# A change to a kernel

A Trainium2 kernel in raw Bass. Each change is traced through the code before it is run; then its result is given, and at the end why.

## The inputs

From the reference program:

~~~python
D_MODEL = 2048
BATCH = 1
SEQ = 256
DEPTH = 1
MIX_WIDTH = D_MODEL
MLA_WIDTH = D_MODEL // 2
HGRN_WIDTH = MIX_WIDTH - MLA_WIDTH
MLA_HEADS = 8
MLA_V_DIM = MLA_WIDTH // MLA_HEADS
MLA_NOPE_DIM = 128
MLA_ROPE_DIM = 64
MLA_Q_RANK = D_MODEL // 4
MLA_KV_RANK = D_MODEL // 8
ROPE_BASE = 10000.0
Q_BLOCK = 128
HGRN_HEADS = 8
HGRN_KEY_DIM = 128
HGRN_VAL_DIM = HGRN_WIDTH // HGRN_HEADS
HGRN_QK_WIDTH = HGRN_HEADS * HGRN_KEY_DIM
HGRN_CHUNK = 64
D_FF = 4 * D_MODEL
NORM_EPS = 1e-6
N_MOD = 6
IN_WIDTH = MLA_Q_RANK + MLA_KV_RANK + MLA_ROPE_DIM + 3 * HGRN_QK_WIDTH + 2 * HGRN_WIDTH
GRID_W = 64
WIN_R = 8
WIN_C = 16
ATTN_HEADS = 8
HEAD_DIM = 128
D_ATTN = ATTN_HEADS * HEAD_DIM
D_CONV = D_MODEL // 2
CONV_WIDTH = 31
CONV_PAD = CONV_WIDTH // 2
D_FF_2 = -(-8 * D_MODEL // (3 * 256)) * 256
EPS = 1e-6
IN_SPLITS = [D_ATTN, D_ATTN, D_ATTN, D_CONV, D_CONV, D_MODEL, D_MODEL]
N_IN = sum(IN_SPLITS)
_drawn_inputs = setup_inputs
def setup_inputs(seed=0):
    out = dict(first_inputs(seed))
    for name, value in second_inputs(seed + 1).items():
        if name != "x":
            out[name + "_2"] = value
    return out
def setup_inputs(seed=0):
    import zlib
    import numpy as np
    out = dict(_drawn_inputs(seed))
    spreads = {}
    factors = {'post_mix_g': 2.77,
     'pre_mlp_g': 2.831,
     'post_mlp_g': 2.819,
     'q_norm_g': 8.0,
     'kv_norm_g': 5.683,
     'hgrn_norm_g': 12.739,
     'hgrn_lb_logits_fwd': 3.093,
     'hgrn_lb_logits_bwd': 3.414,
     'rpb_2': 2.677,
     'conv_ln_b_2': 3.74,
     'b_dw_2': 2.782}
    for name, (base, spread) in spreads.items():
        noise = np.random.default_rng([zlib.crc32(name.encode()), seed]).standard_normal(out[name].shape)
        drawn = base * np.exp(spread * noise) if base else spread * noise
        out[name] = __import__('jax').numpy.asarray(drawn.astype(out[name].dtype))
    for name, factor in factors.items():
        out[name] = (out[name] * factor).astype(out[name].dtype)
    return out
~~~

## The kernel

This version passes the check below. Parts that the changes do not touch are left out, as marked.

~~~python
from contextlib import ExitStack
import numpy as np
import concourse.bass as bass
from concourse import mybir
F32 = mybir.dt.float32
F32R = mybir.dt.float32r
I32 = mybir.dt.int32
U8 = mybir.dt.uint8
ALU = mybir.AluOpType
ACT = mybir.ActivationFunctionType
AX = mybir.AxisListType
P = 128
T = 256
D = 2048
DT = D // P
HEADS = 8
KT = 4
CW = 256
NK = 2
NW = 512
SLOTS = 4
MW = 1024
PAIRS = 1, 2, 2, 2, 1
BLOCKS = len(PAIRS)
FIRST_PAIR = [sum(PAIRS[:b]) for b in range(BLOCKS)]
WIDTH = [2 * P * n for n in PAIRS]
PIECE_ROWS = [4 // n for n in PAIRS]
PIECES = [DT // r for r in PIECE_ROWS]
PIECE_OF = [(b, p) for b in range(BLOCKS) for p in range(PIECES[b])]
FIRST_PIECE = [sum(PIECES[:b]) for b in range(BLOCKS)]
SHIFT_OPS = [sum(PIECE_ROWS[b] for b, _ in PIECE_OF[:n]) for n in range(len(PIECE_OF) + 1)]
OPENING_GROUPS = 2 * DT // 8
MOD_SLOTS = 4
# ... lines 34 to 36 left out
EPS = 1e-6
Q_RANK, KV_RANK, ROPE = 512, 256, 64
D_FF, D_FF2 = 8192, 5632
N_MOD = 6
MLA_SCALE = 192 ** -0.5
NA_SCALE = 128 ** -0.5
GRID_W, WIN_C, WIN_R, GRID_ROWS = 64, 16, 8, 4
RPB_H, RPB_W = 2 * WIN_R - 1, 2 * WIN_C - 1
TAPS = 31
PAD = TAPS // 2
LEVELS = [1, 2, 4, 8, 16, 32, 64]
NARROW = 5
# ... lines 49 to 52 left out
VECTORS = [("c", 16), ("b_mod", 96), ("pre_mix_g", 16), ("post_mix_g", 16), ("pre_mlp_g", 16),
# ... lines 54 to 56 left out
           ("conv_ln_g_2", 8), ("conv_ln_b_2", 8), ("w_dw_2", 8 * TAPS)]
COLUMN, _at = {}, 0
for _name, _rows in VECTORS:
# ... lines 60 to 66 stand in the diff
C_STRIPS = C_HEAD + STRIP + 1
C_COLS = C_STRIPS + 1
def constants():
    c = np.zeros((P, C_COLS), np.float32)
    c[:, C_IDENT:C_IDENT + P] = np.eye(P)
    half = ROPE // 2
    for first in (0, ROPE):
# ... lines 74 to 86 left out
    masks = np.zeros((P, 2, NARROW, STRIP // 2), np.int32)
# ... lines 88 to 95 left out
LATENT_ORDER = 2, 6, 0, 4, 1, 5, 3
# ... lines 97 to 103 stand in the diff
FIRST_LO = {1: (6, 7), 2: (6, 7), 3: (6, 7), 4: (3, 3)}
ROPE_AT = (0, 0), (0, 3), (1, 3)
FIRST_CHUNK = 12
class Packed:
    def __init__(self, source, panels, width=CW, col0=0, row_tiles=DT, depth=KT):
        self.source, self.panels, self.width, self.col0 = source, panels, width, col0
        self.row_tiles, self.depth = row_tiles, min(depth, row_tiles)
        self.n_chunks = row_tiles // self.depth
    def lay_out(self, w):
        cut = w[0, :, self.col0:self.col0 + self.panels * self.width]
        tiles = cut.reshape(self.n_chunks, self.depth, P, self.panels, self.width)
# ... lines 115 to 141 left out
    pieces = []
    for block, p in PIECE_OF:
# ... lines 144 to 150 left out
    def __init__(self, packed, w, act, row_tile=0, row_tiles=DT, panel0=0, tiles=(0, P), out=None,
                 kind="plain", tmp=None):
        self.packed, self.w, self.act, self.row_tile, self.row_tiles = packed, w, act, row_tile, row_tiles
        self.panel0, self.width, self.tiles, self.out, self.kind = panel0, packed.width, tiles, out, kind
        self.tmp = tmp
        self.by_token = kind.startswith("tokens")
        assert packed.depth == min(NK if self.by_token else KT, row_tiles) and row_tile % packed.depth == 0
        self.chunks = [(k, packed.depth) for k in range(0, row_tiles, packed.depth)]
# ... lines 159 to 161 left out
    def __init__(self, name, iters, body, side=(), outer=False):
        self.name, self.iters, self.body, self.side = name, iters, body, list(side)
        self.chunks = [(b, k0, kn) for b, (lin, _, _) in enumerate(body) for k0, kn in lin.chunks]
        if outer:
            self.chunks.sort(key=lambda c: c[1])
        self.n_chunks = len(self.chunks)
        self.n_panels = len(body)
        self.slot_uses = [sum(j % SLOTS == s for j in range(self.n_chunks)) for s in range(SLOTS)]
# ... lines 170 to 172 left out
    pieces = 0
    for ph in phases:
        ph.piece0 = pieces
# ... lines 176 to 178 left out
    chunks, uses, panels, extras, halves = 0, list(uses), 0, 0, 0
    last = [None] * SLOTS
    for ph in phases:
        ph.chunk0, ph.use0, ph.panel0, ph.extra0, ph.half0 = chunks, list(uses), panels, extras, halves
        ph.last_before = list(last)
        for s in range(SLOTS):
            uses[s] += ph.slot_uses[s] * ph.iters
        ph.n_extra = sum(EXTRA[lin.kind] for lin, _, _ in ph.body)
# ... lines 187 to 197 left out
def build(nc, d, out):
    ctx = ExitStack()
    with ctx:
        at = [-(-nc.sbuf_base // 32) * 32]
        SBUF_END = nc.sbuf_usable_end
        def place(name, shape, dt, offset=None):
            size = int(np.prod(shape[1:])) * {F32: 4, F32R: 4, I32: 4, U8: 1}[dt]
            size = -(-size // 32) * 32
            if offset is None:
                offset = at[0]
                at[0] += size
            assert offset + size <= SBUF_END, (name, offset, size)
            return nc.alloc_sbuf_tensor_at(name, shape, dt, offset=offset)
        def sem(name):
            return ctx.enter_context(nc.semaphore(name))
# ... lines 213 to 217 left out
        x_at = at[0]
        x_tok = place("x_tok", [P, 2, D], F32)
        acts_at = at[0]
        acts = place("acts", [P, DT, 2, T], F32R)
        big = at[0]
        at[0] += BIG_BYTES
        half_sum = place("half_sum", [P, 2, 2, T], F32)
        cols = place("cols", [P, N_COLUMNS], F32)
        consts = place("consts", [P, C_COLS], F32)
        masks = place("masks", [P, 2, NARROW, STRIP // 2], U8)
        ones = place("ones", [P, P], F32)
        silu_c = place("silu_c", [P, 2 * DT], F32)
        mods = place("mods", [P, N_MOD * DT], F32)
        gains = place("gains", [P, DT], F32)
        lb = place("lb", [P, 4, HEADS], F32)
        ring = place("ring", [P, 4, T], F32)
# ... lines 234 to 239 stand in the diff
        y_sums = place("y_sums", [P, 2, D // NW], F32)
        x_sums = place("x_sums", [P, 2, D // NW], F32)
        y_root = place("y_root", [P, 2], F32)
        mean_x = place("mean_x", [P, 2], F32)
        parts = place("parts", [P, 2, 2, D // NW], F32)
        whole = place("whole", [P, 2, 2], F32)
        x_root = place("x_root", [P, 2], F32)
        y_before = place("y_before", [P, 2], F32)
# ... lines 248 to 256 stand in the diff
        mod_w = place("mod_w", [P, MOD_SLOTS, MW], F32, big + 72 * size_tile)
        scale_rows = mod_acc[:, 1, 0:NW]
# ... lines 259 to 264 stand in the diff
        hf = place("hf", [P, HEADS, T], F32, x_at + 8 * size_tile)
        a_off = place("a_off", [P, 2, HEADS, P], F32, x_at + 8 * size_tile)
# ... lines 267 to 303 left out
        bias = place("bias", [P, 2, HEADS, GRID_ROWS, GRID_W], F32, big + 72 * size_tile)
# ... lines 305 to 384 left out
        scale_used, shift_used, gains_ready = sem("scale_used"), sem("shift_used"), sem("gains_ready")
# ... lines 386 to 416 left out
        def opening_slot(n, section):
            slot = 2 * (n % 2) + 1 - section
            return (mod_more, slot, more_landed[slot]) if n % 4 >= 2 else (mod_w, slot, mod_landed[slot])
# ... lines 420 to 440 left out
            def __init__(self, sem_, base=0):
                self.sem, self.base = sem_, base
# ... lines 443 to 447 left out
        def count(name, steps):
            if name not in shared:
                shared[name] = [sem(name), 0]
            c = Count(*shared[name])
            shared[name][1] += steps
            return c
        class Split:
            def __init__(self, src, tiles, dst):
                self.src, self.tiles, self.dst = src, tiles, dst
                self.hi = count("split_hi", tiles // 2)
                self.lo = count("split_lo", tiles // 2)
        class Attention:
            def __init__(self, v_tok, prob, prob_t, dst, scale, bias=None, lag=1, paired=False):
                self.dst, self.paired = dst, paired
                self.steps = UNITS + lag + 2 if paired else ATT_STEPS
                self.lag, self.depth = lag, prob.shape[1]
                self.v_tok, self.prob, self.prob_t = v_tok, prob, prob_t
                self.scale, self.bias = scale, bias
                self.scores = count("att_scores", UNITS)
                self.biased = count("att_biased", UNITS if bias is not None else 0)
                self.maxed = count("att_maxed", 2 * UNITS)
                self.exped = count("att_exped", UNITS)
                self.inverted = count("att_inverted", UNITS)
                self.normed = count("att_normed", UNITS)
                self.turned = count("att_turned", UNITS)
                self.moved = count("att_moved", UNITS)
                self.out = count("att_out", HEADS)
                self.hi = count("att_hi", HEADS)
                self.lo = count("att_lo", HEADS)
# ... lines 477 to 497 left out
        class Tokens:
            def __init__(self, y, row, gain=None, partial=False, row_landed=None, stream=True, expand=False):
                self.y, self.row, self.gain, self.partial, self.stream = y, row, gain, partial, stream
                self.expand = expand
                self.row_mm = count("row_mm", 1 if row_landed is None else 0)
                self.row_moved = count("row_moved", 4 if row_landed is None else 0)
                self.row_ready = self.row_moved(4) if row_landed is None else (row_landed, 16)
                self.first_half = count("first_half", 1)
                self.half_added = count("y_half_added", 1 if partial else 0)
                self.squared = count("y_squared", 8)
                self.weighed = count("y_weighed", 5 if partial else 4)
                self.stat = count("y_stat", 5)
                self.added = count("x_added", 8)
                self.crossed = count("y_crossed", 8 if expand else 0)
                self.power = count("w_squared", 8 if expand else 0)
        class Turn:
            def __init__(self, xh, gain, shift=None, parked=None, halves=2, of=None):
                self.xh, self.gain, self.shift, self.parked, self.of = xh, gain, shift, parked, of
                self.squared = count("x_squared", 8 if halves == 1 else 0)
                self.stat = count("x_stat", 3 * halves)
                self.scaled = count("xh_scaled", 0 if of is not None else 2 if halves == 1 else 8)
                self.turned = count("xh_turned", DT)
                self.ring = count("h_ring", DT if shift else 0)
# ... lines 521 to 527 stand in the diff
        o_2 = Tokens(y_2, row_2, partial=True, row_landed=row_2_landed)
        t_3 = Turn(x_tok, column("mix_pre_g_2", 0, DT), halves=1, of=o_2)
        att2 = Attention(v2_tok, prob2, prob2_t, heads_2, NA_SCALE, bias, lag=2)
# ... lines 531 to 549 left out
            return o.added((ADDED if o.expand else ADDED_LATE).index((half, quarter)) + 1)
# ... lines 551 to 561 stand in the diff
        diag_mm, diag_moved = map(sem, ("diag_mm", "diag_moved"))
        ho_stat, ln_stat = Count(sem("ho_stat")), Count(sem("ln_stat"))
        level_mm, level_selected, level_updated, level_placed, off_mm, off_moved = map(
# ... lines 565 to 578 left out
        gate_ready, out_stored = map(sem, ("gate_ready", "out_stored"))
        bias_rows, raw_rows = (t[:].rearrange("p s h i c -> p (s h i c)").rearrange("p (g n c) -> p g n c", n=8, c=GRID_W)
                               for t in (bias, bias_raw))
        block = ctx.enter_context(nc.Block())
        @block.sync
        def _(sp):
            def load_x():
                for half in range(2):
                    sp.dma_start(x_tok[:, half, :], d["x"][0, half * P:(half + 1) * P, :]).then_inc(x_loads, 16)
# ... lines 588 to 597 left out
            def chunk(ph, it, j, first):
# ... lines 599 to 601 left out
                if free is not None:
                    sp.wait_ge(lo_ready, free)
                slot = j % SLOTS
                to = wide[0][:, slot, 0:kn, 0:lin_.width] if lin_.by_token else w_raw[:, slot, 0:kn, 0:lin_.width]
                sp.dma_start(to, lin_.rows(p0 + it * stride, k0).rearrange("p (k n) -> p k n", k=kn)
                             ).then_inc(landed[slot], 16)
# ... lines 608 to 611 left out
            def side(ph, it, n, section, r, i):
                slot = (ph.piece0 + n) % MOD_SLOTS
                if ph.piece0 + n >= MOD_SLOTS:
                    sp.wait_ge(side_products, piece_seq(ph, it, n) - (MOD_SLOTS - 1))
                else:
                    last_use = len(PIECE_OF) - 4 + slot // 2
                    if slot % 2 == 0:
                        sp.wait_ge(scale_used, last_use + 1)
                    else:
                        sp.wait_ge(shift_used, SHIFT_OPS[last_use + 1])
# ... lines 622 to 632 stand in the diff
                    for piece in early_pieces(ph, j):
                        side(ph, 0, *piece)
                    if ph.name == "w_oa" and j == 12:
                        sp.wait_ge(ho_mm, HEADS)
# ... lines 637 to 643 left out
            for g in range(8):
                half, quarter = divmod(g, 4)
                cut = slice(quarter * NW, (quarter + 1) * NW)
                sp.wait_ge(*o_4.added(g + 1))
                sp.dma_start(out[0, half * P:(half + 1) * P, cut], y_4[:, half, cut]).then_inc(out_stored, 16)
# ... lines 649 to 658 stand in the diff
                lin_, p0, _ = ph.body[b]
# ... lines 660 to 669 left out
            for k in range(DT):
                if k >= 4:
                    pool.wait_ge(*t_2.lo(k - 3))
                pool.wait_ge(*t_2.hi(k + 1))
                pool.tensor_scalar(ring[:, k % 4, :], acts[:, k, 0, :].bitcast(F32), tile[:, c0 + k:c0 + k + 1], None,
                                   ALU.subtract).then_inc(t_2.ring.sem, 1)
# ... lines 676 to 696 left out
        def _(pe):
# ... lines 698 to 833 left out
            def beside(ph, j, first):
# ... lines 835 to 875 left out
                if ph.name == "up_0" and first and j < 2:
                    turn(turns[ph.name], range(4 * j + 8, 4 * j + 12))
# ... lines 878 to 888 stand in the diff
                    mm = pe.matmul(ps[i * STRIP:(i + 1) * STRIP, 4, :], ones[:, 0:STRIP],
# ... lines 890 to 896 left out
            def keep_warm(bank, n):
                for _ in range(n):
# ... lines 899 to 918 stand in the diff
                if block:
# ... lines 920 to 925 left out
                for i in range(tiles):
                    mm = pe.matmul(ps[:, 7, i:i + 1], scale_rows[:, i * P:(i + 1) * P],
                                   consts[:, C_STRIPS:C_STRIPS + 1], start=False, stop=True, skip_group_check=True)
                if block == BLOCKS - 1:
# ... lines 930 to 969 stand in the diff
                        kept = BLOCK_CHUNKS[block - 2] - len(INSIDE[block - 1]) if block >= 2 else 0
# ... lines 971 to 982 left out
            def turn_latent():
# ... lines 984 to 986 left out
                for k in range(7):
                    for half in range(2):
                        src = q_tok[:, half, k * P:(k + 1) * P] if k < 4 else \
# ... lines 990 to 1148 left out
        def _(act):
# ... lines 1150 to 1246 left out
            def latent_scale():
                act.wait_ge(lat_stat, 4)
                for b, (tok, rank) in enumerate(((q_tok, Q_RANK), (kv_tok, KV_RANK))):
                    for half in range(2):
                        act.activation(tok[:, half, 0:rank], tok[:, half, 0:rank], ACT.Identity,
                                       scale=lat_root[:, b, half:half + 1]).then_inc(lat_scaled, 1)
            def latent_high():
                act.wait_ge(lat_turned, 1)
                for k in LATENT_ORDER:
                    src = ps[:, k % 4, k // 4 * T:(k // 4 + 1) * T]
                    if k == 6:
                        act.copy(kr, src).then_inc(kr_moved, 1)
                    else:
                        act.activation(lat[:, k, 0, :], src, ACT.Identity, scale=latent_gain(k)).then_inc(lat_hi, 1)
            def keep_rows(n):
                act.wait_ge(rows_summed, n)
                act.wait_ge(mod_mm, OPENING_GROUPS + 2 * (n - 1))
                act.copy(mod_rows[:, :], ps[:, 4, :]).then_inc(rows_kept, 1)
            def keep_row(o):
                for i in range(4):
                    act.wait_ge(*o.row_mm(1))
                    act.copy(o.row[:, i * NW:(i + 1) * NW], ps[:, 4 + i, :]).then_inc(o.row_moved.sem, 1)
            def pieces():
# ... lines 1270 to 1282 stand in the diff
                if o.expand:
                    act.wait_ge(*o.power(7 if half else 6))
                if o.partial:
# ... lines 1286 to 1289 left out
                    src = o.y[:, half, b * NW:(b + 1) * NW]
                else:
# ... lines 1292 to 1295 left out
                    src = ps[:, 2 * bank_pair(ph, b) + half, :]
                act.activation(square, src, ACT.Square,
                               accum_out=y_sums[:, half, b:b + 1]).then_inc(o.squared.sem, 1)
            def scale_half(o, t, half, quarter):
                act.wait_ge(*t.stat(3 * half + 3))
                act.wait_ge(*added_at(o, half, quarter))
                cut = slice(quarter * NW, (quarter + 1) * NW)
                act.activation(t.xh[:, half, cut], x_tok[:, half, cut], ACT.Identity,
                               scale=x_root[:, half:half + 1]).then_inc(t.scaled.sem, 1)
# ... lines 1305 to 1330 left out
            def root(ap, stat, half=0):
                act.wait_ge(*stat(3 * half + 1))
                act.activation(ap, ap, ACT.Sqrt).then_inc(stat.sem, 1)
# ... lines 1334 to 1357 left out
            def beside(ph, it, j, first):
# ... lines 1359 to 1396 left out
                if ph.name == "att_o":
                    if 2 <= j <= 5:
                        for k in (2 * j - 4, 2 * j - 3):
                            act.wait_ge(ln_center, k + 1)
                            act.activation(cb[:, k, :], zc[:, k, :], ACT.Square).then_inc(ln_sq, 1)
# ... lines 1402 to 1407 left out
                    if j in (12, 13):
                        for k in range(4 * j - 48, 4 * j - 44):
                            act.wait_ge(ln_norm, k + 1)
                            act.activation(cb[:, k, :], zc[:, k, :], ACT.Sigmoid,
                                           bias=column("conv_ln_b_2", k)).then_inc(ln_sig, 1)
# ... lines 1413 to 1417 left out
                if ph.name == "conv_o" and j in (5, 7, 9, 11):
                    act.wait_ge(extra, ph.extra0 + j - 3)
# ... lines 1420 to 1465 stand in the diff
                    act.wait_ge(opening_mm, block)
                act.copy(scale_rows[:, 0:WIDTH[block]], ps[:, 6, 0:WIDTH[block]]).then_inc(row_out, 1)
# ... lines 1468 to 1534 left out
            def load_root():
                act.activation(spare[:, 1:2], spare[:, 0:1], ACT.Sqrt)
# ... lines 1537 to 1597 left out
        def _(dve):
# ... lines 1599 to 1682 left out
                w = cols[:, bass.ds(tile + (COLUMN["w_dw_2"] + tap * HEADS), 1)]
# ... lines 1684 to 1749 left out
            def token_evict(ph, b):
# ... lines 1751 to 1765 left out
                else:
# ... lines 1767 to 1770 left out
                    dve.wait_ge(*o.squared(2 * b + 1))
# ... lines 1772 to 1777 left out
            def weigh(o, b):
# ... lines 1779 to 1784 left out
                else:
                    to = o.y[:, :, cut]
                    dve.wait_ge(*o.squared(2 * b + 2))
                dve.tensor_tensor(to, o.y[:, :, cut],
                                  o.row[:, cut].rearrange("p (o n) -> p o n", o=1).to_broadcast([P, 2, NW]),
                                  ALU.mult).then_inc(o.weighed.sem, 1)
# ... lines 1791 to 1797 stand in the diff
                dve.scalar_tensor_tensor(o.row[:, min(b, 2) * NW:(min(b, 2) + 1) * NW], weighed(o, half, b), 2.0 / D, x_tok[:, half, b * NW:(b + 1) * NW], ALU.mult,
                                         ALU.mult, accum_out=parts[:, half, 0, b:b + 1]).then_inc(o.crossed.sem, 1)
            def stream_root(o, t, half):
# ... lines 1801 to 1808 left out
                dve.tensor_scalar(x_root[:, half:half + 1], mean_x[:, half:half + 1], 0.0, EPS, ALU.max,
                                  ALU.add).then_inc(t.stat.sem, 1)
            def inverse_root(sums, ap, stat, squared):
                dve.wait_ge(*squared(8))
                link(dve.tensor_reduce(mean_x[:, :], sums[:, :, :], AX.X, ALU.add))
                link(dve.tensor_scalar(mean_x[:, :], mean_x[:, :], 1.0 / D, None, ALU.mult))
                dve.tensor_scalar(ap, mean_x[:, :], EPS, None, ALU.add).then_inc(stat.sem, 1)
                invert_root(ap, stat)
            def output_sums(o):
                dve.wait_ge(*o.squared(6))
# ... lines 1819 to 2041 left out
            def take_mods(before, bank):
                dve.wait_ge(mod_mm, before + 2)
                at_ = 8 * before
                turned = ps[:, bank, :].rearrange("p (i j s) -> p j i s", j=STRIPS, s=STRIP)[:, :, :, 0]
                to, less = (c.rearrange("p (j i) -> p j i", j=STRIPS)
                            for c in (mods[:, at_:at_ + DT], column("b_mod", at_, DT)))
                dve.tensor_tensor(to, turned, less, ALU.add).then_inc(mods_done, 2)
                dve.wait_ge(mods_done, before + 2)
# ... lines 2050 to 2059 stand in the diff
                        take_block(block - 1)
                    if block == 1:
# ... lines 2062 to 2064 left out
                    for p in range(n):
                        if (block, p) == (1, APPLIED_BEHIND):
                            apply_block(0)
# ... lines 2068 to 2077 stand in the diff
                                if at_piece == p:
                                    remainder(phases[0], 0, 3 * FIRST_PAIR[block - 1] + c)
                        if 0 < block < BLOCKS:
                            for c, at_piece in enumerate(FIRST_LO[block]):
                                if at_piece == p:
                                    remainder(phases[0], 0, 3 * FIRST_PAIR[block] + c)
# ... lines 2084 to 2091 stand in the diff
                tile, slot, arrived = opening_slot(n, 0)
                dve.wait_ge(arrived, 16 * (n // 4 + 1))
# ... lines 2094 to 2105 left out
            def take_block(block):
                t0, tiles = 2 * FIRST_PAIR[block], 2 * PAIRS[block]
# ... lines 2108 to 2122 left out
                dve.scalar_tensor_tensor(gains[:, k], mods[:, DT + t0:DT + t0 + tiles], 1.0,
                                         column("pre_mix_g", t0, tiles), ALU.add, ALU.mult).then_inc(gains_ready, 1)
                dve.wait_ge(gains_ready, block + 1)
# ... lines 2126 to 2143 stand in the diff
                        dve.tensor_tensor(lb[:, 2 * i, :], column(name, 0, HEADS), column(name, HEADS, HEADS),
                                          ALU.subtract).then_inc(lb_diff, 1)
# ... lines 2146 to 2214 left out
            def level_update(step):
# ... lines 2216 to 2218 left out
                late, early = 1 - way, way
# ... lines 2220 to 2232 left out
            def rope_angles(part):
                c1 = 6.28125
                c2 = float(np.float32(np.floor((TWO_PI - c1) * 2 ** 21) / 2 ** 21))
                c3 = TWO_PI - c1 - c2
                magic = 12582912.0
                if part == 0:
                    dve.wait_ge(pos_landed, 16)
                    link(dve.tensor_copy(ang[:, 1, :], pos_i[:, :]))
                    link(dve.tensor_scalar(ang[:, 1, :], ang[:, 1, :], consts[:, C_FREQ:C_FREQ + 1], None, ALU.mult))
                    link(dve.tensor_copy(ang[:, 0, :], ang[:, 1, :]))
                    return
# ... lines 2244 to 2253 left out
            def rope(i):
# ... lines 2255 to 2260 left out
                turned = ps[:, 4 + i, 0:n * T].rearrange("p (h t) -> p h t", t=T)
                sin, cos = (cos_sin[:, k:k + 1, :].to_broadcast([P, n, T]) for k in (1, 0))
                dve.tensor_tensor(rot[:, 0:n, :], turned, sin, ALU.mult).then_inc(rot_done, 1)
# ... lines 2264 to 2297 left out
def follow_stream(eng, phases, split, evict, hooks, beside, opening=None, boundary=None, boundaries=()):
# ... lines 2299 to 2326 left out
    before = None
    for ph, after in zip(phases, [*phases[1:], None]):
# ... lines 2329 to 2332 left out
                run(ph, it, False, (ph, it - 1, last, False), after)
# ... lines 2334 to 2354 stand in the diff
def kernel(**inputs):
    import concourse.bacc as bacc
# ... lines 2357 to 2365 stand in the diff
    apart = {"w_uq": w_uq, "w_ukv": heads.transpose(0, 1, 3, 2, 4).reshape(1, KV_RANK, -1)}
# ... lines 2367 to 2376 left out
~~~

## The check

Each version is built for the chip and then run in the instruction-level simulator with its race detector on. The run must end, and the outputs must be finite and agree with the reference within bounds. A version can fail by a data race, a semaphore race, a deadlock, NaN or inf, wrong values, a read of memory that it has not written, or a refusal by the build. The simulator fills memory that was never written with NaN and refuses most reads of bytes that still belong to an earlier tile.

## Change 1, to the kernel above

~~~diff
--- before.py
+++ after.py
@@ -60,7 +60,6 @@
     COLUMN[_name] = _at
     _at += _rows
 N_COLUMNS = _at
-V_TILES = -(-N_COLUMNS // P)
 C_IDENT, C_RT, C_WIN, C_FREQ, C_HEAD = 0, 128, 256, 320, 321
 STRIP = 32
 STRIPS = P // STRIP
@@ -97,7 +96,7 @@
 LATENT_ROUNDED = {2: 1, 0: 3, 4: 3, 1: 5, 5: 5, 3: 6}
 BLOCK_CHUNKS = [3 * n for n in PAIRS]
 KEPT = 2
-EARLY_TURNS = 2
+WARM_BEHIND = 2
 APPLIED_BEHIND = 2
 INSIDE = {1: (2, 4, 7), 2: (1, 2, 4, 6, 7), 3: (1, 2, 4, 6, 7), 4: (1, 2, 3, 3)}
 LATER_LO = {1: (3, 5), 2: (0, 1, 3, 5), 3: (0, 1, 3, 5), 4: (0, 1, 3, 3), 5: (0,)}
@@ -234,6 +233,7 @@
         rstd = place("rstd", [P, T], F32)
         small = place("small", [P, 16, 4], F32)
         spare = place("spare", [P, 2], F32)
+        eps = place("eps", [P, 1], F32)
         square = ring[:, 0:2, :].rearrange("p k t -> p (k t)")
         gate_col = place("gate_col", [P, DT], F32)
         lat_root = place("lat_root", [P, 2, 2], F32)
@@ -248,9 +248,7 @@
         size_tile = T * 4
         ps = ctx.enter_context(nc.psum_tensor("ps", [P, 8, 512], F32))
         ident = consts[:, C_IDENT:C_IDENT + P]
-        v_rows = place("v_rows", [P, V_TILES, P], F32, big + 2 * D * 4)
-        masks_i = place("masks_i", [P, NARROW * STRIP], I32, big + (2 * D + V_TILES * P) * 4)
-        x_diag = place("x_diag", [P, 2, P], F32, big + 24 * size_tile)
+        masks_i = place("masks_i", [P, NARROW * STRIP], I32, big + 2 * D * 4)
         x_turned = place("x_turned", [P, DT, T], F32, big + 48 * size_tile)
         mod_acc_2 = place("mod_acc_2", [P, 2, MW], F32, big + 48 * size_tile)
         mod_acc = place("mod_acc", [P, 2, MW], F32, big + 64 * size_tile)
@@ -259,6 +257,7 @@
         mod_more = place("mod_more", [P, MOD_SLOTS, MW], F32, big)
         tmp_up = place("tmp_up", [P, 2, 2, T], F32, big + 88 * size_tile)
         lat = place("lat", [P, 6, 2, T], F32R, x_at)
+        x_squares = place("x_squares", [P, DT, T], F32, x_at)
         a_diag = place("a_diag", [P, HEADS, 2, P], F32, x_at)
         a_units = a_diag[:].rearrange("p h s t -> p (h s) t")
         a_near = square.rearrange("p (u t) -> p u t", t=STRIP)
@@ -521,7 +520,7 @@
                 self.hi = count("h_high", DT)
                 self.lo = count("h_low", DT)
         row_3_landed, row_4_landed = sem("row_3_landed"), sem("row_4_landed")
-        t_1 = Turn(x_tok, gains, (mods, 0), x_turned, 1)
+        opening_ring, opening_hi, opening_lo = map(sem, ("opening_ring", "opening_hi", "opening_lo"))
         att1 = Attention(v1_tok, prob1, prob1_t, att_out, MLA_SCALE, lag=3, paired=True)
         o_1 = Tokens(y_1, row_1, gate_col, True, expand=True)
         t_2 = Turn(xh_1, gains, (mods, 3 * DT))
@@ -551,11 +550,12 @@
         def streamed(t, half, quarter):
             return t.scaled(2 * quarter + half + 1) if t.of is None else added_at(t.of, half, quarter)
         dve_chain = sem("dve_chain")
-        loads = sem("loads")
-        const_set, cols_turned, cols_moved, x_parked = map(
-            sem, ("const_set", "cols_turned", "cols_moved", "x_parked"))
+        const_set, cols_landed, consts_landed, masks_landed = map(
+            sem, ("const_set", "cols_landed", "consts_landed", "masks_landed"))
+        x_turned_landed = [sem(f"x_turned_landed{q}") for q in range(4)]
+        xt_squared, xt_folded, xt_summed, xt_root, xt_scaled = map(
+            sem, ("xt_squared", "xt_folded", "xt_summed", "xt_root", "xt_scaled"))
         x_loads = sem("x_loads")
-        late_loads = sem("late_loads")
         c_sig, c_silu = map(sem, ("c_sig", "c_silu"))
         lb_diff, lb_sig, f_sig, lb_done, f_done, k_done, ksum_done, q_done = map(
             sem, ("lb_diff", "lb_sig", "f_sig", "lb_done", "f_done", "k_done", "ksum_done", "q_done"))
@@ -622,11 +622,14 @@
                 col = (section - 2) * D + i * MW
                 sp.dma_start(mod_w[:, slot, :], w_mod[bass.ds(it * (2 * P) + r * P, P), col:col + MW]
                              ).then_inc(mod_landed[slot], 16)
-            for n, (block, p) in enumerate(PIECE_OF):
+            def load_turned_x():
+                for q in range(4):
+                    sp.dma_start(x_turned[:, 4 * q:4 * q + 4, :].rearrange("p k t -> p (k t)"),
+                                 d["x_turned"][:, 4 * q * T:4 * (q + 1) * T]).then_inc(x_turned_landed[q], 16)
+            load_turned_x()
+            for block, p in PIECE_OF:
                 opening_piece(block, p, 1)
                 opening_piece(block, p, 0)
-                if n == 0:
-                    load_x()
             for ph in phases[1:]:
                 for j in range(ph.n_chunks):
                     chunk(ph, 0, j, True)
@@ -649,10 +652,8 @@
             sp.wait_ge(out_stored, 8 * 16)
         @block.gpsimd
         def _(pool):
-            pool.dma_start(masks_i[:, :], d["masks"]).then_inc(late_loads, 16)
-            for dst, src in vector_loads(d, v_rows, early=False):
-                pool.dma_start(dst, src).then_inc(late_loads, 16)
             pool.dma_start(pos_i[:, :], d["positions"][0:1, :].to_broadcast([P, T])).then_inc(pos_landed, 16)
+            pool.dma_start(masks_i[:, :], d["masks"]).then_inc(masks_landed, 16)
             ph = phases[0]
             for j in range(ph.n_chunks):
                 b, k0, kn = ph.chunks[j]
@@ -878,11 +879,6 @@
                 if ph.name == "att_o" and j == 5:
                     pe.wait_ge(ln_fold, 2)
                     pe.matmul(ps[:, 5, 0:T], ones[:, :], folded[:, 1, :], start=True, stop=True).then_inc(ln_mm, 1)
-            def turn_vectors(tiles):
-                for t in tiles:
-                    rows = min(P, N_COLUMNS - t * P)
-                    pe.transpose(ps[:, 4 + t // 4, (t % 4) * P:(t % 4) * P + rows], v_rows[0:rows, t, :],
-                                 consts[0:rows, C_IDENT:C_IDENT + rows]).then_inc(cols_turned, 1)
             def sum_rows(acc):
                 sums = acc[:].rearrange("p g n -> p (g n)")
                 for i in range(STRIPS):
@@ -899,20 +895,25 @@
                     pe.matmul(ps[:, bank, 128:384], ident, consts[:, C_IDENT:C_IDENT + 2 * P], start=True, stop=True,
                               skip_group_check=True)
             def scale_piece(block, p):
-                n = FIRST_PIECE[block] + p
                 w, rows = WIDTH[block], PIECE_ROWS[block]
-                tile, slot, arrived = opening_slot(n, 1)
-                pe.wait_ge(arrived, 16 * (n // 4 + 1))
-                if p == 0 and block:
+                together = STRIPS // rows
+                if p % together < together - 1:
+                    return
+                first = p - together + 1
+                if first == 0 and block:
                     pe.wait_ge(row_out, block)
-                for k in range(rows):
-                    turn, strip = divmod(rows * p + k, STRIPS)
-                    c = DT + rows * p + k
+                for at_piece in range(first, p + 1):
+                    n = FIRST_PIECE[block] + at_piece
+                    pe.wait_ge(opening_slot(n, 1)[2], 16 * (n // 4 + 1))
+                for strip in range(STRIPS):
+                    tile, slot, _ = opening_slot(FIRST_PIECE[block] + first + strip // rows, 1)
+                    k = strip % rows
+                    c = DT + rows * first + strip
                     mm = pe.matmul(ps[strip * STRIP:(strip + 1) * STRIP, 6, 0:w],
                                    silu_c[:, c:c + 1].to_broadcast([P, STRIP]),
-                                   tile[:, slot, k * w:(k + 1) * w], start=turn == 0,
-                                   stop=turn == DT // STRIPS - 1, skip_group_check=True)
-                mm.then_inc(scale_used, 1)
+                                   tile[:, slot, k * w:(k + 1) * w], start=first == 0,
+                                   stop=rows * first == DT - STRIPS, skip_group_check=True)
+                mm.then_inc(scale_used, together)
             def block_columns(block):
                 tiles = 2 * PAIRS[block]
                 pe.wait_ge(shift_used, SHIFT_OPS[FIRST_PIECE[block] + PIECES[block]])
@@ -930,40 +931,27 @@
                     mm.then_inc(mod_mm, OPENING_GROUPS)
                 else:
                     mm.then_inc(opening_mm, 1)
-            def turn_x(half):
-                pe.wait_ge(*t_1.scaled(2))
-                for quarter in range(4):
-                    if half:
-                        pe.wait_ge(x_parked, quarter + 1)
-                    for i in range(4):
-                        k = 4 * quarter + i
-                        mm = pe.matmul(ps[:, quarter, i * P:(i + 1) * P], t_1.xh[:, half, k * P:(k + 1) * P],
-                                       x_diag[:, half, :], start=True, stop=True)
-                    mm.then_inc(t_1.turned.sem, 2)
+            def sum_squares():
+                pe.wait_ge(xt_folded, 4)
+                for k in range(2):
+                    mm = pe.matmul(ps[:, 3, 0:T], ones[:, :], x_squares[:, k, :], start=k == 0, stop=k == 1)
+                mm.then_inc(xt_summed, 1)
             def opening_chunk(block, c):
                 ph, j = phases[0], 3 * FIRST_PAIR[block] + c
-                pe.wait_ge(*t_1.lo(ph.chunks[j][1] + 2))
-                if j == 0:
-                    pe.wait_ge(x_parked, 8)
-                if j < 3:
-                    pe.wait_ge(cols_moved, V_TILES)
+                pe.wait_ge(opening_lo, ph.chunks[j][1] + 2)
                 token_chunk(ph, j)
             def start():
-                pe.wait_ge(loads, 16 * N_EARLY)
-                turn_vectors([0])
-                pe.wait_ge(const_set, 2)
-                pe.wait_ge(cols_moved, 1)
+                pe.wait_ge(consts_landed, 16)
+                pe.wait_ge(const_set, 3)
                 pe.wait_ge(c_silu, 1)
                 for p in range(PIECES[0]):
                     scale_piece(0, p)
-                    if p == 1:
-                        pe.wait_ge(late_loads, 16 * N_LATE)
-                        turn_vectors(range(1, V_TILES))
-                    if p == EARLY_TURNS:
-                        turn_x(0)
+                    if p == 0:
+                        sum_squares()
+                    if p == WARM_BEHIND:
+                        keep_warm(7, 3)
                 keep_warm(7, 4)
                 block_columns(0)
-                turn_x(1)
                 for block in range(1, BLOCKS):
                     n = PIECES[block]
                     for p in range(n):
@@ -1270,13 +1258,6 @@
                 for i in range(8):
                     quarter, half = divmod(i, 2)
                     yield i, half, slice(quarter * NW, (quarter + 1) * NW)
-            def turn_norm(t):
-                for i, half, cut in pieces():
-                    if i:
-                        act.wait_ge(*t.squared(i))
-                    act.activation(square, x_tok[:, half, cut], ACT.Square,
-                                   accum_out=x_sums[:, half, i // 2:i // 2 + 1]).then_inc(t.squared.sem, 1)
-                root(x_root[:, :], t.stat)
             def square_last(o, ph, half):
                 b = ph.n_panels - 1
                 act.wait_ge(*o.squared(2 * b + half))
@@ -1420,46 +1401,36 @@
                     split_tiles(s_merged, j - 5, j - 3)
                 if ph.name == "in_qk" and first and j == 4:
                     act.activation(cb[:, 4:8, :], cb[:, 4:8, :], ACT.Sigmoid).then_inc(cb_sig, 1)
-            def move_vectors(tiles):
-                for t in tiles:
-                    rows = min(P, N_COLUMNS - t * P)
-                    act.wait_ge(cols_turned, tiles[-1] + 1)
-                    act.copy(cols[:, t * P:t * P + rows],
-                             ps[:, 4 + t // 4, (t % 4) * P:(t % 4) * P + rows]).then_inc(cols_moved, 1)
             def start():
-                for dst, src in vector_loads(d, v_rows, early=True):
-                    act.dma_start(dst, src).then_inc(loads, 16)
-                act.dma_start(consts[:, :], d["consts"]).then_inc(loads, 16)
-                move_vectors([0])
-                act.wait_ge(cols_moved, 1)
+                act.dma_start(cols[:, :], d["columns"]).then_inc(cols_landed, 16)
+                act.dma_start(consts[:, :], d["consts"]).then_inc(consts_landed, 16)
+                act.wait_ge(cols_landed, 16)
                 act.activation(silu_c[:, 0:DT], column("c", 0, DT), ACT.Sigmoid).then_inc(c_sig, 1)
-                act.wait_ge(x_loads, 32)
-                turn_norm(t_1)
-                move_vectors(range(1, V_TILES))
-                park_x(0)
+                for q in range(4):
+                    act.wait_ge(x_turned_landed[q], 16)
+                    act.activation(x_squares[:, 4 * q:4 * q + 4, :], x_turned[:, 4 * q:4 * q + 4, :],
+                                   ACT.Square).then_inc(xt_squared, 1)
+                act.wait_ge(const_set, 3)
+                load_root()
+                act.wait_ge(xt_summed, 1)
+                act.activation(rstd[:, :], ps[:, 3, 0:T], ACT.Sqrt, scale=1.0 / D, bias=eps[:, :]).then_inc(xt_root, 1)
                 scale_row(0)
                 round_chunk(phases[0], 0, 0, True)
-                park_x(1)
-                act.wait_ge(x_parked, 8)
                 for block in range(BLOCKS):
                     if block:
                         for c in range(KEPT):
                             round_chunk(phases[0], 0, 3 * FIRST_PAIR[block] + c, True)
                         scale_row(block)
+                    act.wait_ge(xt_scaled, block + 1)
                     act.wait_ge(gains_ready, block + 1)
                     for k in range(2 * FIRST_PAIR[block], 2 * (FIRST_PAIR[block] + PAIRS[block])):
                         act.activation(acts[:, k, 0, :], x_turned[:, k, :], ACT.Identity, scale=gains[:, k:k + 1],
-                                       bias=mods[:, k:k + 1]).then_inc(t_1.hi.sem, 1)
+                                       bias=mods[:, k:k + 1]).then_inc(opening_hi, 1)
                     for c in range(KEPT if block else 1, BLOCK_CHUNKS[block]):
                         round_chunk(phases[0], 0, 3 * FIRST_PAIR[block] + c, True)
                     if block == ROPE_AT[-1][0]:
                         act.wait_ge(angles, 2)
                         act.activation(cos_sin[:, :, :], ang[:, 0:2, :], ACT.Sin).then_inc(sines, 1)
-            def park_x(half):
-                for quarter in range(4):
-                    act.wait_ge(*t_1.turned(8 * half + 2 * quarter + 2))
-                    act.copy(x_turned[:, 4 * quarter:4 * quarter + 4, half * P:(half + 1) * P],
-                             ps[:, quarter, :].rearrange("p (i t) -> p i t", i=4)).then_inc(x_parked, 1)
             def scale_row(block):
                 act.wait_ge(scale_used, FIRST_PIECE[block] + PIECES[block])
                 if block:
@@ -1791,7 +1762,7 @@
             def cross(o, b, half):
                 last = b == D // NW - 1
                 if o is o_1 and b == 0 and half == 0:
-                    dve.wait_ge(x_loads, 64)
+                    dve.wait_ge(x_loads, 32)
                 if 2 * b + half:
                     dve.wait_ge(*o.crossed(2 * b + half))
                 dve.wait_ge(*o.weighed(4 + half if last else b + 1))
@@ -2050,10 +2021,13 @@
             def start():
                 dve.memset(spare[:, :], 1.0).then_inc(const_set, 1)
                 dve.memset(ones[:, :], 1.0).then_inc(const_set, 1)
+                dve.memset(eps[:, :], EPS).then_inc(const_set, 1)
+                dve.wait_ge(cols_landed, 16)
                 dve.wait_ge(c_sig, 1)
                 dve.tensor_tensor(silu_c[:, DT:2 * DT], silu_c[:, 0:DT], column("c", 0, DT),
                                   ALU.mult).then_inc(c_silu, 1)
                 dve.wait_ge(c_silu, 1)
+                fold_squares()
                 for block in range(BLOCKS + 1):
                     n = PIECES[block] if block < BLOCKS else 1
                     if block:
@@ -2068,10 +2042,11 @@
                         if block < BLOCKS:
                             shift_piece(block, p)
                         if (block, p) == (0, 1):
-                            inverse_root(x_sums, x_root[:, :], t_1.stat, t_1.squared)
-                            for half in range(2):
-                                dve.tensor_scalar(x_diag[:, half, :], ident, x_root[:, half:half + 1], None,
-                                                  ALU.mult).then_inc(t_1.scaled.sem, 1)
+                            dve.wait_ge(xt_root, 1)
+                            dve.reciprocal(rstd[:, :], rstd[:, :]).then_inc(xt_root, 1)
+                            dve.wait_ge(xt_root, 2)
+                        if block < BLOCKS and p == (1 if block == 0 else 0):
+                            scale_x(block)
                         if block:
                             done = BLOCK_CHUNKS[block - 1] - len(LATER_LO[block])
                             for c, at_piece in enumerate(LATER_LO[block], done):
@@ -2084,8 +2059,25 @@
                         if (block, p) in ROPE_AT:
                             rope_angles(ROPE_AT.index((block, p)))
                         if (block, p) == (1, 4):
-                            dve.wait_ge(late_loads, 16 * N_LATE)
+                            dve.wait_ge(masks_landed, 16)
                             link(dve.tensor_copy(masks[:].rearrange("p a l t -> p (a l t)"), masks_i[:, :]))
+            def fold_squares():
+                dve.wait_ge(xt_squared, 2)
+                dve.tensor_tensor(x_squares[:, 0:4, :], x_squares[:, 0:4, :], x_squares[:, 4:8, :],
+                                  ALU.add).then_inc(xt_folded, 1)
+                dve.wait_ge(xt_squared, 4)
+                dve.tensor_tensor(x_squares[:, 8:12, :], x_squares[:, 8:12, :], x_squares[:, 12:16, :],
+                                  ALU.add).then_inc(xt_folded, 1)
+                dve.wait_ge(xt_folded, 2)
+                dve.tensor_tensor(x_squares[:, 0:4, :], x_squares[:, 0:4, :], x_squares[:, 8:12, :],
+                                  ALU.add).then_inc(xt_folded, 1)
+                dve.wait_ge(xt_folded, 3)
+                dve.tensor_tensor(x_squares[:, 0:2, :], x_squares[:, 0:2, :], x_squares[:, 2:4, :],
+                                  ALU.add).then_inc(xt_folded, 1)
+            def scale_x(block):
+                k = slice(2 * FIRST_PAIR[block], 2 * (FIRST_PAIR[block] + PAIRS[block]))
+                root = rstd[:].rearrange("p (o t) -> p o t", o=1).to_broadcast([P, 2 * PAIRS[block], T])
+                dve.tensor_tensor(x_turned[:, k, :], x_turned[:, k, :], root, ALU.mult).then_inc(xt_scaled, 1)
             def shift_piece(block, p):
                 n = FIRST_PIECE[block] + p
                 width, rows = WIDTH[block], PIECE_ROWS[block]
@@ -2126,18 +2118,17 @@
             def apply_block(block):
                 t0 = 2 * FIRST_PAIR[block]
                 tiles = range(t0, t0 + 2 * PAIRS[block])
-                if block == 0:
-                    dve.wait_ge(x_parked, 5)
-                else:
-                    dve.wait_ge(*t_1.lo(t0))
+                dve.wait_ge(xt_scaled, block + 1)
+                if block:
+                    dve.wait_ge(opening_lo, t0)
                 for k in tiles:
                     dve.tensor_scalar(ring[:, k % 4, :], x_turned[:, k, :], gains[:, k:k + 1], mods[:, k:k + 1],
-                                      ALU.mult, ALU.add).then_inc(t_1.ring.sem, 1)
+                                      ALU.mult, ALU.add).then_inc(opening_ring, 1)
                 for k in tiles:
-                    dve.wait_ge(*t_1.ring(k + 1))
-                    dve.wait_ge(*t_1.hi(k + 1))
+                    dve.wait_ge(opening_ring, k + 1)
+                    dve.wait_ge(opening_hi, k + 1)
                     dve.tensor_tensor(acts[:, k, 1, :], ring[:, k % 4, :], acts[:, k, 0, :].bitcast(F32),
-                                      ALU.subtract).then_inc(t_1.lo.sem, 1)
+                                      ALU.subtract).then_inc(opening_lo, 1)
             def forget_step(j):
                 if j == 29:
                     for i, name in enumerate(("hgrn_lb_logits_fwd", "hgrn_lb_logits_bwd")):
@@ -2334,21 +2325,14 @@
         before = (ph, ph.iters - 1, last, ph.iters == 1)
 def chunk_ids(ph, b):
     return [j for j, (bb, _, _) in enumerate(ph.chunks) if bb == b]
-def vector_loads(d, v_rows, early):
-    for name, rows in VECTORS:
-        src = d[name].rearrange("a (r p) -> (a r) p", p=P) if name != "w_dw_2" else \
-            d[name][0].rearrange("j (r p) -> (j r) p", p=P)
-        done = 0
-        while done < rows:
-            tile, at_row = divmod(COLUMN[name] + done, P)
-            n = min(rows - done, P - at_row)
-            if early == (tile == 0):
-                yield v_rows[at_row:at_row + n, tile, :], src[done:done + n, :]
-            done += n
-N_VECTOR_LOADS = sum((COLUMN[n] + r - 1) // P - COLUMN[n] // P + 1 for n, r in VECTORS)
-N_EARLY_VECTORS = sum(COLUMN[n] < P for n, _ in VECTORS)
-N_EARLY = 1 + N_EARLY_VECTORS
-N_LATE = 1 + N_VECTOR_LOADS - N_EARLY_VECTORS
+def vector_columns(inputs):
+    rows = []
+    for name, n in VECTORS:
+        a = inputs[name] if name != "w_dw_2" else inputs[name][0]
+        rows.append(np.asarray(a).reshape(n, P))
+    return np.ascontiguousarray(np.concatenate(rows, 0).T)
+def turned_x(x):
+    return np.ascontiguousarray(x[0].T.reshape(DT, P, T).transpose(1, 0, 2)).reshape(P, DT * T)
 INPUTS = ["x", "positions", "rpb_2"]
 ROWS = ["mix_post_g_2", "ffn_post_g_2"]
 MIRRORED = "rpb_2",
@@ -2357,9 +2341,10 @@
     from concourse.bass_utils import run_bass_kernel_spmd
     nc = bacc.Bacc("TRN2", target_bir_lowering=False, num_devices=1)
     arrays, d = {}, {}
-    for name in INPUTS + ROWS + [n for n, _ in VECTORS]:
+    for name in INPUTS + ROWS:
         arrays[f"in_{name}"] = np.ascontiguousarray(inputs[name][..., ::-1] if name in MIRRORED else inputs[name])
     arrays["in_consts"], arrays["in_masks"] = constants()
+    arrays["in_columns"], arrays["in_x_turned"] = vector_columns(inputs), turned_x(inputs["x"])
     heads = inputs["w_uq"].reshape(1, Q_RANK, HEADS, P + ROPE)
     w_uq = np.concatenate([heads[..., :P].reshape(1, Q_RANK, -1), heads[..., P:].reshape(1, Q_RANK, -1)], 2)
     heads = inputs["w_ukv"].reshape(1, KV_RANK, HEADS, 2, P)
~~~

### Trace

1. The hunks in order.
- V_TILES goes; EARLY_TURNS becomes WARM_BEHIND, also 2.
- `eps` [P,1] is added.
- `v_rows` and `x_diag` go; `masks_i` moves to `big + 2*D*4`. `x_squares` [P,16,256] is placed at `x_at`.
- `t_1` becomes three semaphores: `opening_ring`, `opening_hi`, `opening_lo`.
- `loads` and `late_loads` split into `cols_landed`, `consts_landed`, `masks_landed`; `x_turned_landed[4]` and the `xt_*` semaphores are added.
- SP loads `x_turned` in four DMAs and drops the early `load_x`.
- Pool loads positions, then masks.
- PE drops `turn_vectors` and `turn_x`. `scale_piece` works in groups of four strips (bank 6), and `sum_squares` uses bank 3.
- ACT drops `turn_norm`, `move_vectors` and `park_x`; it squares `x_turned` and writes `rstd`.
- The `x_loads` wait goes from 64 to 32.
- DVE gains `fold_squares` and `scale_x`, and waits on `masks_landed`.
- The host gains `columns` and `x_turned`.

2. Space and overlap. `eps` is 32 padded bytes. `x_squares` is 16*256*4 = 16384 bytes, exactly the size of `x_tok`. `mod_more` is 4*1024*4 = 16384 bytes from `big`, so `masks_i`, at big+16384 and 640 bytes long, starts where it ends. `x_turned` covers tiles 48 to 63, below `mod_acc` at 64. Some other placements in `big` are left out, so occupancy of the masks bytes before (1, 4) is not fully shown; nothing printed touches them.

3. Host layout. `x[0].T` is [2048, 256]; reshape to [16,128,256] and transpose to [128,16,256] gives `x_turned[p,k,t]` = x[t, 128k+p]. Slice q takes columns 4qT to 4(q+1)T, matching tiles 4q to 4q+3. `vector_columns` stacks n rows of 128 in VECTORS order and transposes, matching COLUMN offsets. Closed.

4. `scale_piece`. Block 0 has rows=4, together=1: p=0 starts, p=3 stops (4*3 = 12 = DT-STRIPS). Block 1 has rows=2, together=2: p=0 returns; p=1 takes first=0, pieces n=4,5, strips 0..3 with k=0,1,0,1 and c=16..19, and increments by 2. p=7 takes first=6, 2*6=12, and stops. Each strip is its own quadrant, so `start` at first=0 clears only its own bits. Block 4 is like block 0. The total is 32.
Can the delayed increment stall SP? The refill lines are left out, but a four-piece rotation asks `scale_used` >= n-3. The pair (8,9) then needs 6, given by pair (4,5). Between pairs PE may do a chunk at (1,2), which needs DVE to reach `apply_block(0)` before piece n=6; that needs shift data up to n=5 and only early counts. At (2,2) the chunk rests on `FIRST_LO[1]` and block 1's columns. The last-use waits for the side slots ask 29 or 30 and fall in block 4. No cycle is visible.

5. Squares. ACT waits `x_turned_landed[q]` and writes four tiles each. DVE waits `xt_squared` 2 before adding tiles 0..3 and 4..7, and 4 before 8..15. It waits `xt_folded` 2 and 3 before the dependent adds. PE waits `xt_folded` 4, then sums tiles 0 and 1 through `ones`; `const_set` 3 covers `ones`. The result is the sum over all 2048 features per token, in 256 columns of bank 3.

6. Root. ACT waits `const_set` 3, so `spare` and `eps` are written. It waits `xt_summed` 1 and writes sqrt(sum/D + eps). DVE waits `xt_root` 1, inverts in place, waits 2, then runs `scale_x(0)`. Its wait for `xt_squared` 4 orders every ACT square before the in-place scaling. Is bank 3 reused by `token_chunk` too early? `opening_chunk` waits `opening_lo`, which follows `xt_scaled`, which follows `xt_root`. That closes it.

7. Apply. ACT waits `xt_scaled` block+1 and `gains_ready` block+1. DVE waits `opening_lo` 2 before block 1 reuses ring slots 0 and 1. Tiles 2..5 map to slots 2,3,0,1. Each subtraction waits `opening_ring` and `opening_hi` k+1. `scale_x(block)` comes at (block,0), before ACT needs that block. Closed.

8. The waits removed with `loads` need their readers found. The old PE start had `pe.wait_ge(loads, 16 * N_EARLY)`, covering `consts` too, since N_EARLY was 1 plus the early vectors. PE then turned the vectors, ACT waited `cols_turned` and raised `cols_moved`, ACT computed the sigmoid and raised `c_sig`, and DVE waited `c_sig`. DVE therefore followed the landing of `consts`.
Now ACT has `act.wait_ge(cols_landed, 16)` and never waits on `consts_landed`. The only printed wait on it is PE's `pe.wait_ge(consts_landed, 16)`.

9. Does DVE read `consts` before hearing from PE? ROPE_AT[0] is (0,0), so at block 0, p=0 `rope_angles(0)` runs:
`dve.tensor_scalar(ang[:, 1, :], ang[:, 1, :], consts[:, C_FREQ:C_FREQ + 1], None, ALU.mult)`.
Its own wait is `pos_landed` 16, a different DMA from Pool. DVE's earlier visible waits are `cols_landed` 16, `c_sig` 1, `c_silu` 1, `xt_squared` 2 and 4, `xt_folded` 2 and 3, and the shift piece's `arrived` at 16. `c_sig` and `xt_squared` come from ACT, which at those points has waited only `cols_landed` and `x_turned_landed`. The `arrived` increment is the SP load of piece 0, a first use of its slot. `xt_root` 1, which would carry PE's wait, is taken only at (0,1), after this read.

10. Could queue order close it? `consts` is issued by ACT after `cols`, so even a FIFO reading of `cols_landed` would not cover it. The Trainium skill's DMA page also says completion is not FIFO per issuing engine and that the full completion count is what shows data has landed. ACT's later instructions do not wait for its own DMA. The rest of `shift_piece` is left out; its printed wait is only on the arrival, and its unchanged lines cannot name the new `consts_landed`. The DMA write of `consts` and the DVE read of column C_FREQ are therefore unordered by the printed lines.

11. Remaining places. Masks wait `masks_landed` 16 before the copy. The `x_loads` wait of 32 fits one load of two halves, since the early pair is gone. `keep_warm(7, 3)` reads `consts` on PE after its wait and precedes `block_columns(0)`; it writes only columns 128:384. `silu_c` is covered by `c_silu`.

12. Ranking. The arithmetic and the piece grouping hold, and no deadlock appears. The fault met first is the `consts` read at (0,0): in time the data has probably landed behind the larger x load, so values would likely be right, but no semaphore orders the pair on any schedule. The race detector is expected to report the DMA write of `consts` against the DVE read in `rope_angles(0)`. What could overturn this is an unseen wait inside `shift_piece`.

Verdict before the run: it fails with a data race (chance of passing: 14 in 100).

### Result

The version failed with a data race.

~~~text
RaceCondition: Single-core race (core 0)
READ(consts_56) without proper synchronization with prior op WRITE(consts_56) that updates consts_landed to 16, but this READ only waited on consts_landed >= 0. The prior op is SDMA packets on HWDGE queue of Activation (qActDynamicHW) engines 0,1,2,3,4,5,6,7,8,9,10,11,12,13,14,15 (#1 on engine 0).
Prior Instruction I-12793 : ACT DMACopy out=[dt.float32@consts_56_set:[[355, 128], [1, 355]]] in=[dt.float32@in_consts_set:[[355, 128], [1, 355]]] queue=qActDynamicHW mode=Copy oob_is_err=True cce_op=AluOpType.bypass single_packet=False ant_dge_precooked=True  update:S[consts_landed]+=16
Current Instruction I-15905 : DVE TensorScalarPtr wait:S[dve_chain]>=1 out=[dt.float32@ang_103_set+256:[[768, 128], [1, 256]]] in=[dt.float32@ang_103_set+256:[[768, 128], [1, 256]], dt.float32@consts_56_set+320:[[355, 128], [1, 1]]] op0=AluOpType.mult reverse0=False op1=AluOpType.bypass reverse1=False apply_transpose=False is_tensor_scalar_addr=False is_scalar_tensor_tensor=False is_tensor_tensor_scan=False negate_second_output=False  update:S[dve_chain]++1
~~~

## Trying a fix

Step 9 found it. The message's WRITE is ACT's `consts` DMA, raising `consts_landed` to 16; its READ at `consts_56_set+320` is `C_FREQ` in `rope_angles(0)`, waiting only `dve_chain`>=1. DVE needs that landing itself, beside `pos_landed`, before its first printed `consts` read.

~~~diff
--- before.py
+++ after.py
@@ -2229,4 +2229,5 @@
                 if part == 0:
                     dve.wait_ge(pos_landed, 16)
+                    dve.wait_ge(consts_landed, 16)
                     link(dve.tensor_copy(ang[:, 1, :], pos_i[:, :]))
                     link(dve.tensor_scalar(ang[:, 1, :], ang[:, 1, :], consts[:, C_FREQ:C_FREQ + 1], None, ALU.mult))
~~~

The full count of 16 orders the whole `consts` write before this read and every later DVE read. ACT issues that DMA before any wait in its `start`, so the new wait adds no cycle, and no count or space changes. The remaining risk is a fault hidden behind the first: another reader of `consts` or `cols` in left-out lines, a stall from the grouped `scale_used` increments, or an early reuse of `x_squares`. Chance of passing: 79 in 100.

The patched version read memory that it had not written, or went out of bounds.

~~~text
RuntimeError: Attempt to read data for sbuf tensor mean_x_73 (id: 30) accessed memory that's uninitialized
~~~

### A second try, on top of the first

The first cause held: the `consts` race is gone, and a fault it hid shows. The message names `mean_x` but neither instruction nor engine. Of the printed lines only `inverse_root` writes `mean_x`, as sum of squares over `D`; change 1 removed its opening call on `x_sums` and put per-token roots in `rstd`. `stream_root` reads `mean_x[:, half:half + 1]` for `o_1`; its left-out lines likely add the `cross` and power sums to the old mean. It needs mean x squared, token on partition, raw, without `EPS`. The folded `x_squares` hold this: with each 128-token half stationary and `ones[:, 0:1]` moving, PE puts the sums in bank 3, columns 256 and 257, and DVE scales them. This needs neither `x_tok` nor another SBUF buffer.

~~~diff
--- before.py
+++ after.py
@@ -936,4 +936,8 @@
                 for k in range(2):
                     mm = pe.matmul(ps[:, 3, 0:T], ones[:, :], x_squares[:, k, :], start=k == 0, stop=k == 1)
+                for half in range(2):
+                    for k in range(2):
+                        mm = pe.matmul(ps[:, 3, T + half:T + half + 1], x_squares[:, k, half * P:(half + 1) * P],
+                                       ones[:, 0:1], start=k == 0, stop=k == 1)
                 mm.then_inc(xt_summed, 1)
             def opening_chunk(block, c):
@@ -2046,4 +2050,5 @@
                             dve.reciprocal(rstd[:, :], rstd[:, :]).then_inc(xt_root, 1)
                             dve.wait_ge(xt_root, 2)
+                            link(dve.tensor_scalar(mean_x[:, :], ps[:, 3, T:T + 2], 1.0 / D, None, ALU.mult))
                         if block < BLOCKS and p == (1 if block == 0 else 0):
                             scale_x(block)
~~~

`xt_summed` now rises after all three sums, which finish in turn, so a later `start` clears bits but no data. DVE reads bank 3 after ACT's root and before it feeds `opening_lo`, which guards the bank's reuse. Token 128*half+p lands on partition p, as in `x_tok`. No semaphore count of the new code changes except `dve_chain`, through `link`. The risk is the left-out part of `stream_root`, or another value lost with `t_1`. Chance of passing: 82 in 100.

The patched version passed the check.

The race disappeared after the first try and the uninitialized read after the second, though the patched version was not run on a chip. The patch cures both faults: it supplies a wait and a value that were missing. Only DVE's work after the new wait can no longer overlap a late `consts` load. What `stream_root` adds to `mean_x` stayed a guess at left-out lines. The wait could also stand in DVE's `start`, beside `cols_landed`.

## Why change 1 failed

A read of loaded bytes needs a path to the completion of its DMA, such as that DMA's full completion count. The rule is in the Trainium skill's DMA page. Before the change, the shared `loads` count and the hand-offs after it protected the read. After it the read had no such path, so a chip could also read a stale frequency column if the load is late; that is not run.

The second fault has its own rule: a value that a removed call left for a later reader must still be produced, on the partitions where that reader takes it. Before the change, the opening `inverse_root` call protected that later read.

The trace in hindsight. The forecast was right. Steps 8 to 10 decided it, and the message settles the doubt about an unseen wait inside `shift_piece`.

Step 4 is false in part: "The last-use waits for the side slots ask 29 or 30" holds for even slots. Odd slots wait `SHIFT_OPS[29]` or `SHIFT_OPS[30]`, which are 68 and 72.

Step 7's "`scale_x(block)` comes at (block,0)" is false for block 0: `scale_x(0)` comes at (0,1), after the reciprocal. ACT's wait on `xt_scaled` covers it all the same.

Step 12's "The arithmetic and the piece grouping hold" went too far on the arithmetic. Step 1 lists what each engine drops but leaves out DVE's `inverse_root(x_sums, ...)`, so no later step asked what else that call wrote. The first try's run showed the loss of `mean_x` as a second fault, which the race had hidden, and the patched version passed once it was written again.

Step 4's refill wait and step 11's load count rested on left-out lines; the patched version passed with both as they were.

To carry over. When one load semaphore is split or a chain of hand-offs is removed, list every engine that reads each loaded buffer and find its own path to that buffer's full completion count. Also list what else a removed helper call wrote, and who reads it later.
